# A change to a kernel

A Trainium2 kernel in raw Bass. Each change is traced through the code before it is run; then its result is given, and at the end why.

## The inputs

From the reference program:

~~~python
D_MODEL = 2048
BATCH = 1
SEQ = 256
DEPTH = 2
N_META = 16
N_A = DEPTH // 2
N_B = DEPTH - N_A
HG_KDIM = 128
HG_HEADS = D_MODEL // HG_KDIM
HG_FDIM = HG_HEADS * HG_KDIM
HG_VDIM = D_MODEL // HG_HEADS
CHUNK = 64
FOX_HEADS = 16
FOX_HDIM = D_MODEL // FOX_HEADS
Q_BLOCK = 128
EPS = 1e-6
MASK_VALUE = -1e30
DEPTH_2 = 1
D_MIX = D_MODEL
CONV_CH = D_MIX // 2
HEAD_DIM = 64
N_Q_HEADS = (D_MIX - CONV_CH) // HEAD_DIM
N_KV_HEADS = 2
GQA_GROUP = N_Q_HEADS // N_KV_HEADS
ATTN_CH = N_Q_HEADS * HEAD_DIM
KV_CH = N_KV_HEADS * HEAD_DIM
IN_COLS = 2 * CONV_CH + ATTN_CH + 2 * KV_CH
CONV_K = 31
WINDOW = 128
BLOCK = 128
ROT_DIM = HEAD_DIM // 4
ROPE_THETA = 500000.0
N_KEYS = 128
N_EXPERTS = N_KEYS * N_KEYS
PEER_HEADS = 8
PEER_KEY_DIM = 256
PEER_HALF = PEER_KEY_DIM // 2
PEER_TOPK = 16
PEER_CHUNK = 128
_drawn_inputs = setup_inputs
def setup_inputs(seed=0):
    out = dict(first_inputs(seed))
    for name, value in second_inputs(seed + 1).items():
        if name != "x":
            out[name + "_2"] = value
    return out
def setup_inputs(seed=0):
    import zlib
    import numpy as np
    out = dict(_drawn_inputs(seed))
    spreads = {}
    factors = {'gamma_lb': 3.989,
     'a_out_norm': 2.921,
     'kv_norm': 5.494,
     'fox_b_f': 3.08,
     'fox_k_norm': 7.097,
     'b_norm': 5.394,
     'b_q_norm': 7.122,
     'norm1_g_2': 9.299,
     'conv_ln_g_2': 28.96,
     'conv_ln_b_2': 30.04,
     'q_norm_g_2': 31.841,
     'k_norm_g_2': 32.836,
     'attn_sinks_2': 57.656,
     'norm2_g_2': 21.488,
     'b_in_2': 8.0,
     'conv_dw_b_2': 8.0}
    for name, (base, spread) in spreads.items():
        noise = np.random.default_rng([zlib.crc32(name.encode()), seed]).standard_normal(out[name].shape)
        drawn = base * np.exp(spread * noise) if base else spread * noise
        out[name] = __import__('jax').numpy.asarray(drawn.astype(out[name].dtype))
    for name, factor in factors.items():
        out[name] = (out[name] * factor).astype(out[name].dtype)
    return out
~~~

## The kernel

This version passes the check below. Parts that the changes do not touch are left out, as marked.

~~~python
from contextlib import ExitStack
import numpy as np
import concourse.bass as bass
from concourse import mybir
ALU = mybir.AluOpType
ACT = mybir.ActivationFunctionType
F32 = mybir.dt.float32
F32R = mybir.dt.float32r
BF16 = mybir.dt.bfloat16
U32 = mybir.dt.uint32
I32 = mybir.dt.int32
AX_X = mybir.AxisListType.X
P = 128
D = 2048
KT = D // P
META = 16
SEQ = 256
L = META + SEQ
HEADS = 16
EPS = 1e-6
NEG = -1e30
CH = 64
NCH = SEQ // CH
MID = CH // 2 - 1
# ... lines 25 to 74 left out
MASK_H = 2 * P + META
TAB_H = MASK_H + L
MASK_F = 2 * META + 3 * P
MASK_S = 3 * P
TAB_S = MASK_S + 2 * P
def constants():
# ... lines 81 to 98 left out
    reset[META::CH] = 0.0
# ... lines 100 to 108 left out
    m[:, MASK_H:TAB_H] = reset
    m[:, TAB_H + MASK_F + MASK_S:-P] = rot
    m[:, -P:] = r[:, None] // HD == r[None, :] // HD
    same = r[:, None] // CH == r[None, :] // CH
    m[:, 0:2 * P] = np.tile(same & (r[:, None] <= r[None, :]), (1, 2))
    m[:META, 2 * P:MASK_H] = r[:META, None] <= r[None, :META]
    k1, k2 = np.arange(META + P)[None, :], np.arange(L)[None, :]
    f = m[:, TAB_H:TAB_H + MASK_F]
    f[:, :META + P] = np.where(k1 <= META + r[:, None], 0.0, NEG)
    f[:, META + P:] = np.where(k2 <= META + P + r[:, None], 0.0, NEG)
# ... lines 119 to 125 left out
def static(v):
    return isinstance(v, int)
def need(eng, sem, value):
    if not static(value) or value > 0:
        eng.wait_ge(sem, value)
def within(i, n):
    return not static(i) or 0 <= i < n
class Chain:
    def __init__(self, eng, sem):
        self.eng, self.sem, self.base, self.n = eng, sem, 0, 0
# ... lines 136 to 160 left out
    def next(self):
        t = Tile.__new__(Tile)
        t.k = T_CONV if static(self.n) and self.n == T_WOUT - 1 else self.k + 1
        t.q = (self.q + 1) % 4
        t.m = self.m + (self.q == 3)
        t.n = self.n + 1
        return t
def build(nc, hT_in, params_in, consts_in, masks_in, pos_in, keys_in, w_in, u_in, v_in, out):
    with ExitStack() as ctx:
        def sem(name):
            return ctx.enter_context(nc.semaphore(name))
        def tensor(stack, name, shape, dt=F32, **kw):
            return stack.enter_context(nc.sbuf_tensor(name, shape, dt, **kw))
# ... lines 174 to 197 left out
        bank = [ctx.enter_context(nc.psum_tensor(f"bank{i}", [P, 512], F32)) for i in range(4)]
        bank_pair = [ctx.enter_context(nc.psum_tensor(f"banks{i}", [P, 2, 512], F32)) for i in (4, 6)]
        bank += [pair[:, i, :] for pair in bank_pair for i in range(2)]
        g = Named()
        with ExitStack() as st:
            (g.qr, g.fr, g.vr, g.zr, g.qs, g.fg, g.kk, g.zs, g.sq_q, g.sq_f, g.sq_z, g.logf, g.cum, g.dmid, g.dlast,
             g.e_mid, g.e_nmid, g.e_cum, g.e_last, g.qi, g.ki, g.qe, g.ks, g.osq, g.lnv, g.rn, g.on, g.mm) = (
                tensor(st, "g_" + name, [P, L]) for name in ("qr", "fr", "vr", "zr", "qs", "fg", "kk", "zs", "sq_q",
                                                             "sq_f", "sq_z", "logf", "cum", "dmid", "dlast", "e_mid",
                                                             "e_nmid", "e_cum", "e_last", "qi", "ki", "qe", "ks",
# ... lines 208 to 213 stand in the diff
            g.oml = tensor(st, "g_oml", [P, KT])
            g.tmp = tensor(st, "g_tmp", [P, 4, KT])
            g.mask = tensor(st, "g_mask", [P, TAB_H])
        f = Named()
        with ExitStack() as st:
            f.kT = tensor(st, "f_kT", [P, HEADS, L])
            f.vT = tensor(st, "f_vT", [P, HEADS, L])
            f.LF = tensor(st, "f_LF", [P, SEQ])
            f.LA = tensor(st, "f_LA", [P, SEQ], BF16)
# ... lines 223 to 227 left out
            with ExitStack() as s2:
                (f.kr, f.ksq, f.lnv, f.rn) = (
                    tensor(s2, "fk_" + name, [P, L]) for name in ("kr", "ksq", "lnv", "rn"))
                (f.fx, f.fa, f.fl, f.fF, f.ones) = (
                    tensor(s2, "ff_" + name, [HEADS, L]) for name in ("fx", "fa", "fl", "fF", "ones"))
                f.part = tensor(s2, "ff_part", [HEADS, 2, L], BF16)
            with ExitStack() as s2:
                (f.qr, f.qn, f.zr, f.zz, f.mm) = (
                    tensor(s2, "fq_" + name, [P, SEQ]) for name in ("qr", "qn", "zr", "zz", "mm"))
                f.qsq, f.zsig, f.qrn = sq2[:, 0, 0:SEQ], sq2[:, 1, 0:SEQ], root[:, 0:SEQ]
                f.vs = tensor(s2, "f_vs", [P, L])
# ... lines 239 to 245 stand in the diff
             c.half, c.cos, c.sin, c.rstd, c.ksq, c.krn) = (
                tensor(st, "c_" + name, [P, SEQ]) for name in ("gr", "ar", "sg", "kr", "vr", "v1", "k1",
                                                               "qr", "q1", "qsq", "qrn", "qn", "qf", "t1",
                                                               "half", "cos", "sin", "rstd", "ksq", "krn"))
            c.hc = tensor(st, "c_hc", [P, SEQ + TAPS - 1])
            c.acc = tensor(st, "c_acc", [P, SEQ])
            c.acc1 = tensor(st, "c_acc1", [P, SEQ])
            c.side = tensor(st, "c_side", [P, 8, SEQ])
            c.kn = tensor(st, "c_kn", [P, SEQ])
# ... lines 255 to 272 left out
        with ExitStack() as st:
# ... lines 274 to 276 left out
            with ExitStack() as s2:
                e.coef_lo = tensor(s2, "e_coef_lo", [P, 2, SEQ], F32R)
            with ExitStack() as s2:
                e.act = tensor(s2, "e_act", [P, N_ACT, SEQ])
# ... lines 281 to 304 left out
        def par(name, j=0, n=1, rows=P):
            at = PARAMS[name][0]
            return params[0:rows, bass.ds(at + j, n)]
        def con(name, rows=P):
            at, n = CONSTS[name]
            return consts[0:rows, at:at + n]
        token_at = {nc.scalar: 0, nc.vector: 0, nc.gpsimd: 0}
        def lone(eng):
            token_at[eng] = (token_at[eng] + 1) % 8
            k = 8 * list(token_at).index(eng) + token_at[eng]
            if eng is nc.scalar:
                eng.activation(token[:, k:k + 1], con("one"), ACT.Copy)
# ... lines 317 to 324 left out
        def at3(t, j, cols=slice(None)):
            return t[:, bass.ds(j, 1), cols]
# ... lines 327 to 347 left out
        preset = sem("preset")
        ones_set = sem("ones_set")
        cols_all, cols_q = slice(0, L), slice(META, L)
        block = ctx.enter_context(nc.Block())
        def split_hi(act, t):
            act.wait_ge(w_loaded[t.q], 16 * t.m + 16)
            for half in range(2):
                need(act, halves_done, 2 * t.n + half - 3 if not static(t.n) or t.n not in RESUMED else 2 * T_CONV)
                act.activation(whi[:, (2 * t.q + half) % 4, :], raw[:, t.q, half * 1024:(half + 1) * 1024],
                               ACT.Copy).then_inc(w_hi_done, 1)
        def split_lo(eng, t, half):
            eng.wait_ge(w_hi_done, 2 * t.k + half + 1)
            slot, at = (2 * t.q + half) % 4, slice(half * 1024, (half + 1) * 1024)
            eng.tensor_tensor(wlo[:, t.q, at], raw[:, t.q, at], whi[:, slot, :].bitcast(F32),
                              ALU.subtract).then_inc(w_lo_done[half], 1)
        def project(te, t, x, cols, skipped=0, ps=None, halves=(0, 1)):
            n = cols.stop - cols.start
            need(te, evacuated, t.n - 1 - skipped)
            ps = bank[t.q % 2][:, 0:n] if ps is None else ps
            for half in halves:
# ... lines 368 to 371 left out
                for k in range(8):
                    kk = half * 8 + k
                    hi, lo = whi[:, slot, k * P:(k + 1) * P], wlo[:, t.q, kk * P:(kk + 1) * P]
                    te.matmul(ps, hi, x[0][:, kk, cols], start=(kk == 0), stop=False)
                    te.matmul(ps, hi, x[1][:, kk, cols], start=False, stop=False)
                    last = te.matmul(ps, lo, x[0][:, kk, cols], start=False, stop=(kk == KT - 1))
                last.then_inc(halves_done, 1)
        RESUMED = (T_WOUT, T_WOUT + 1)
        def project_fp32(te, t, x, n, pieces=range(KT)):
# ... lines 381 to 421 left out
        def out_tensor(te, ch, spec):
            base, x, cols, _, _, _ = spec
            n = cols.stop - cols.start
            if base not in FIRST:
                te.wait_ge(x_split, SPLITS[base])
            def body(i):
                for s in range(4):
# ... lines 429 to 432 left out
                    else:
                        project(te, Tile(base, i, s), x, slice(0, n))
# ... lines 435 to 444 left out
        def out_scalar(act, ch, spec):
            base, _, cols, gain, y, _ = spec
            n = cols.stop - cols.start
            def body(i):
                for s in range(4):
                    j, t = out_steps(base, i, s)
                    if splits_next(base, j) and not split_before(base, j):
                        split_hi(act, t.next())
                    if within(j - 1, KT):
                        act.wait_ge(evacuated, t.n)
                        lone(act)
                        if base == T_BOUT:
                            act.activation(at3(y, j - 1), at3(hT, j - 1, cols), ACT.Copy, scale=par(gain, j - 1))\
                                .then_inc(xn1_done, 1)
                        else:
                            act.activation(at3(y[0], j - 1, slice(0, n)), at3(hT, j - 1, cols), ACT.Copy,
# ... lines 461 to 463 left out
                        act.activation(one3(sq2[:, (s - 1) % 2, 0:n]), at3(hT, j - 1, cols), ACT.Square)\
# ... lines 465 to 473 left out
        def out_vector(ve, ch, spec, halves):
            base, _, cols, gain, y, nroot = spec
            n = cols.stop - cols.start
            def body(i):
                for s in range(4):
                    j, t = out_steps(base, i, s)
                    if within(j - 1, KT):
                        ve.wait_ge(halves_done, 2 * t.n)
                        ve.tensor_tensor(at3(hT, j - 1, cols), one3(bank[(t.q + 3) % 4 % 2][:, 0:n]),
                                         at3(hT, j - 1, cols), ALU.add).then_inc(evacuated, 1)
# ... lines 484 to 486 left out
                    if within(j - 1, KT) and base != T_BOUT:
                        ve.wait_ge(x_hi_done, SPLITS[base] + j)
                        ve.scalar_tensor_tensor(at3(y[1], j - 1, slice(0, n)), at3(hT, j - 1, cols),
                                                par(gain, j - 1), at3(y[0], j - 1, slice(0, n)).bitcast(F32),
# ... lines 491 to 506 left out
        def out_pool(po, ch, spec, halves):
            base = spec[0]
            def body(i):
                for s in range(4):
                    if splits_next(base, 4 * i + s) and not split_before(base, 4 * i + s):
                        for half in halves:
                            split_lo(po, Tile(base, i, s).next(), half)
            ch.run(body, 0, 3, 1)
        masks_f, masks_c, masks_r = sem("masks_f"), sem("masks_c"), sem("masks_r")
        gates_done = sem("gates_done")
        fg_done = sem("fg_done")
        logf_done = sem("logf_done")
        cum_done = sem("cum_done")
        exps_done = sem("exps_done")
        factors_done = sem("factors_done")
        vT_done = sem("vT_done")
        v_done = sem("v_done")
        kT_done = sem("kT_done")
        kst_done = sem("kst_done")
# ... lines 526 to 532 stand in the diff
        osum_done = sem("osum_done")
        orn_done = sem("orn_done")
        m_done = sem("m_done")
# ... lines 536 to 546 stand in the diff
            def squares(k):
                for kk in range(4):
                    last = te.matmul(SUM[:, 0:L], con("ones"), sqi[:, 4 * k + kk, :], start=(k + kk == 0),
                                     stop=(k + kk == 6))
                return last
            def first_tile(t):
                te.wait_ge(first_sq, 1)
                squares(0)
                te.wait_ge(x_split, 8)
                project(te, t, xa, cols_all, halves=(0,))
                te.wait_ge(first_sq, 2)
                squares(1)
                te.wait_ge(x_split, SPLITS[T_HGRN])
                project(te, t, xa, cols_all, halves=(1,))
                te.wait_ge(sq_done, 2)
                squares(2)
                te.wait_ge(sq_done, 4)
                squares(3).then_inc(sum_done, 1)
            def body(h):
                t = [Tile(T_HGRN, h, s) for s in range(4)]
                p = h - 1
                if static(h) and h == 0:
# ... lines 569 to 574 stand in the diff
                    for n, cs in enumerate(tok):
                        te.transpose(B_VT[:, n * P:(n + 1) * P], g.vr[:, cs], con("ident"))
                    te.transpose(B_VT[0:META, 2 * P:3 * P], g.vr[:, 0:META], con("ident")).then_inc(vT_done, 1)
                if within(h, HEADS):
                    project(te, t[1], xa, cols_all)
                if static(h) and h == HEADS:
                    out_piece(te, T_AOUT, 0, range(0, 14))
                if within(p, HEADS):
                    te.wait_ge(factors_done, h)
                    need(te, kst_done, p)
                    te.transpose(B_KT[:, 0:P], g.ks[:, tok[0]], con("ident"))
                    te.transpose(B_KT[0:CH, P:2 * P], g.ks[:, META + P:META + P + CH], con("ident"))
                    te.transpose(B_KT[0:META, 2 * P:3 * P], g.ks[:, 0:META], con("ident")).then_inc(kT_done, 1)
# ... lines 588 to 594 stand in the diff
                    te.matmul(SUM[:, 0:L], con("ones"), g.osq[:], start=True, stop=True).then_inc(osum_done, 1)
                if within(h, HEADS):
                    project(te, t[2], xa, cols_all)
                if static(h) and h == HEADS:
                    out_piece(te, T_AOUT, 1, range(0, 6))
                if static(h) and h == HEADS + 1:
                    out_piece(te, T_AOUT, 1, range(10, 14))
                if within(p, HEADS):
                    te.wait_ge(kst_done, h)
                    te.wait_ge(v_done, h)
# ... lines 605 to 633 stand in the diff
            for k in range(4):
                act.wait_ge(hT_loaded[k], 16)
                for kk in range(4 * k, 4 * k + 4):
                    act.activation(xa[0][:, kk, :], hT[:, kk, :], ACT.Copy, scale=par("a_norm", kk))\
                        .then_inc(x_hi_done, 1)
                if k == 1:
                    split_hi(act, Tile(T_HGRN, 0, 0))
            for k in range(2, 4):
                act.activation(sqi[:, 4 * k:4 * k + 4, :], hT[:, 4 * k:4 * k + 4, :], ACT.Square)\
                    .then_inc(sq_done, 2)
            split_hi(act, Tile(T_HGRN, 0, 1))
            act.wait_ge(preset, 2)
# ... lines 646 to 649 left out
            def body(h):
                t = [Tile(T_HGRN, h, s) for s in range(4)]
                p = h - 1
                if within(h, HEADS) and not (static(h) and h == 0):
                    split_hi(act, t[0].next())
                if within(p, HEADS):
                    act.wait_ge(evacuated, 4 * p + 4)
                    act.activation(g.sq_f[:], g.fr[:], ACT.Sigmoid).then_inc(gates_done, 1)
                    act.activation(g.sq_q[:], g.qr[:], ACT.Sigmoid)
# ... lines 659 to 672 stand in the diff
                    act.activation(g.e_nmid[:], g.dmid[:], ACT.Exp, scale=-1.0)
                    act.activation(g.e_cum[:], g.cum[:], ACT.Exp)
                    act.activation(g.e_last[:], g.dlast[:], ACT.Exp, scale=-1.0).then_inc(exps_done, 1)
                if within(h, HEADS):
                    split_hi(act, t[2].next())
                if static(h) and h == HEADS:
                    split_hi(act, Tile(T_AOUT, 0, 1))
                if within(p, HEADS):
                    act.wait_ge(kT_done, h)
                    act.activation(g.kst[:, 0, :], B_KT[:, 0:P], ACT.Copy)
                    act.activation(g.kst[0:CH, 1, :], B_KT[0:CH, P:2 * P], ACT.Copy)
                    act.activation(g.kst[0:META, 2, :], B_KT[0:META, 2 * P:3 * P], ACT.Copy).then_inc(kst_done, 1)
                if within(h - 2, HEADS):
                    act.wait_ge(osum_done, h - 1)
                    ch.link(act.activation(g.lnv[:], SUM[:, 0:L], ACT.Ln, bias=con("eps"), scale=1.0 / P))
                    act.activation(g.rn[:], g.lnv[:], ACT.Exp, scale=-0.5).then_inc(orn_done, 1)
                if within(h, HEADS):
                    split_hi(act, t[3].next())
                if within(h - 2, HEADS):
                    act.wait_ge(m_done, h - 1)
                    lone(act)
                    act.activation(at3(xb[0], h - 2), one3(g.mm[:]), ACT.Copy).then_inc(mhi_done, 1)
            ch.run(body, 2, HEADS, 2)
# ... lines 696 to 702 stand in the diff
            ve.tensor_tensor(g.tmp[:, 3, :], par("gamma1", 0, KT), g.tmp[:, 0, :], ALU.subtract).then_inc(preset, 1)
            def square(k):
                ve.wait_ge(hT_loaded[k], 16)
                ve.tensor_tensor(sqi[:, 4 * k:4 * k + 4, :], hT[:, 4 * k:4 * k + 4, :], hT[:, 4 * k:4 * k + 4, :],
                                 ALU.mult).then_inc(first_sq, 1)
            square(0)
            for k in range(KT):
                if k == 8:
                    split_lo(ve, Tile(T_HGRN, 0, 0), 0)
# ... lines 712 to 727 left out
            def body(h):
# ... lines 729 to 734 left out
                if within(p, HEADS):
                    ve.wait_ge(gates_done, 2 * h - 1)
                    ch.link(ve.tensor_scalar(g.fg[:], g.sq_f[:], g.oml[:, bass.ds(p, 1)], g.lb[:, bass.ds(p, 1)],
# ... lines 738 to 740 left out
                    ve.tensor_tensor(g.qs[:], g.qr[:], g.sq_q[:], ALU.mult)
                    ve.wait_ge(logf_done, h)
                    ch.link(ve.tensor_tensor_scan(g.cum[:], g.mask[:, MASK_H:TAB_H], g.logf[:], 0.0, ALU.mult, ALU.add))
                    ve.tensor_copy(g.dmid[:, 0:META], g.cum[:, 0:META])
                    cc = chunks(g.cum)
                    ve.tensor_tensor(chunks(g.dmid), cc, cc[:, :, MID:MID + 1].broadcast_to([P, NCH, CH]),
                                     ALU.subtract)
                    ve.tensor_scalar(g.dlast[:, 0:META], g.cum[:, 0:META], g.cum[:, META - 1:META], None,
                                     ALU.subtract)
                    ve.tensor_tensor(chunks(g.dlast), cc, cc[:, :, CH - 1:CH].broadcast_to([P, NCH, CH]),
                                     ALU.subtract).then_inc(cum_done, 1)
                if within(h, HEADS):
                    evac(t[0], g.qr)
                    split_lo(ve, t[1].next(), 0)
                if within(p, HEADS):
# ... lines 756 to 766 stand in the diff
                    ve.wait_ge(att_done, h)
                    lone(ve)
                    ve.copy_predicated(g.att[:, 0:2 * P], g.mask[:, 0:2 * P].bitcast(U32), B_AT[:, 0:2 * P])
                    ve.copy_predicated(g.att[0:META, 2 * P:MASK_H], g.mask[0:META, 2 * P:MASK_H].bitcast(U32),
                                       B_AT[0:META, 2 * P:MASK_H]).then_inc(masked_done, 1)
                if within(h - 2, HEADS):
                    ve.wait_ge(orn_done, h - 1)
                    ch.link(ve.scalar_tensor_tensor(g.on[:], B_O[:, 0:L], par("a_out_norm", h - 2), g.rn[:],
                                                    ALU.mult, ALU.mult))
# ... lines 776 to 785 left out
                if within(p, HEADS):
                    ve.wait_ge(ds_done, h)
                    ch.link(ve.tensor_copy(g.state[:, 0, :], B_DS[:, 0:P]))
                    for c_ in range(1, NCH):
                        end = META + CH * c_ - 1
                        ins = ve.scalar_tensor_tensor(g.state[:, c_, :], g.state[:, c_ - 1, :],
                                                      g.e_cum[:, end:end + 1], B_DS[:, c_ * P:(c_ + 1) * P],
                                                      ALU.mult, ALU.add)
                        if c_ < NCH - 1:
                            ch.link(ins)
                    ins.then_inc(states_done, 1)
            ch.run(body, 2, HEADS, 2)
        def hgrn_pool(po, ch):
            split_lo(po, Tile(T_HGRN, 0, 0), 1)
            def body(h):
                for s in range(4):
                    split_lo(po, Tile(T_HGRN, h, s).next(), 1)
            ch.run(body, 0, HEADS, 0)
            split_lo(po, Tile(T_AOUT, 0, 1), 1)
# ... lines 805 to 829 left out
        def kv_scalar(act, ch):
            def body(i):
                for u in range(2):
                    h = 2 * i + u
                    tk, tv = Tile(T_KV, i, 2 * u), Tile(T_KV, i, 2 * u + 1)
                    if within(h, HEADS):
                        split_hi(act, tk.next())
# ... lines 837 to 840 left out
                    if within(h, HEADS):
                        lone(act)
                        act.activation(at3(xb[0], h), at3(hT, h), ACT.Copy, scale=par("b_norm", h))\
                            .then_inc(x_hi_done, 1)
                        split_hi(act, tv.next())
# ... lines 846 to 850 left out
            split_hi(act, Tile(T_QZ, 0, 0))
        def forget_scalar(act, ch):
            act.wait_ge(evacuated, T_FORGET + 1)
            ch.link(act.activation(f.fa[:], f.fx[:], ACT.Abs, bias=par("b_f", rows=HEADS)))
# ... lines 855 to 891 left out
        def forget_vector(ve, ch):
            ve.wait_ge(evacuated, T_FORGET + 1)
            ch.link(ve.tensor_scalar(f.fF[:], f.fx[:], par("b_f", rows=HEADS), 0.0, ALU.add, ALU.min))
# ... lines 895 to 906 left out
        def kv_pool(po, ch):
            po.memset(f.ones[:], 1.0).then_inc(ones_set, 1)
            def body(i):
                for s in range(4):
                    split_lo(po, Tile(T_KV, i, s).next(), 1)
            ch.run(body, 0, HEADS // 2, 0)
            split_lo(po, Tile(T_QZ, 0, 0), 1)
# ... lines 914 to 921 left out
        scores_done = sem("scores_done")
        logits_done = sem("logits_done")
        expp_done = sem("expp_done")
        probs_done = sem("probs_done")
        pt_done = sem("pt_done")
        ptc_done = sem("ptc_done")
        fo_done = sem("fo_done")
        fm_done = sem("fm_done")
        B_SC, B_PT, B_PM, B_FO = bank[3], bank[4], bank[5], bank[6]
        K0 = META + P
        GS = (slice(0, K0), slice(K0, MASK_F))
        sums_turned = sem("sums_turned")
        def qz_tensor(te, ch):
            def body(i):
                for u in range(2):
                    h = 2 * i + u
                    if within(h, HEADS):
                        project(te, Tile(T_QZ, i, 2 * u), xb, cols_q)
                    if static(h) and h == HEADS:
                        out_piece(te, T_BOUT, 0, range(0, 4))
                    if static(h) and h == HEADS + 1:
                        out_piece(te, T_BOUT, 1, range(4, 9))
                    if within(h - 2, HEADS):
                        te.wait_ge(ptc_done, h - 1)
                        need(te, fm_done, h - 2)
                        te.matmul(B_FO[:, 0:SEQ], f.pt[:, 3, :], f.pt[:, 0:2, :], start=True, stop=False)
                        te.matmul(B_FO[:, 0:SEQ], f.pm[:, 2, :], f.pm[:, 0:2, :], start=False, stop=False)
# ... lines 949 to 954 left out
                    if within(h - 1, HEADS):
# ... lines 956 to 958 left out
                        for n in range(2):
                            qs = slice(n * P, (n + 1) * P)
                            keys = slice(0, K0) if n == 0 else slice(0, L)
                            te.matmul(one3(B_SC[:, GS[n]]), f.qn[:, qs], at3(f.kT, h - 1, keys), start=True,
                                      stop=False)
                            last = te.matmul(B_SC[:, GS[n]], f.LA[:, qs], f.RA[:, keys], start=False, stop=True)
# ... lines 965 to 970 left out
                    if static(h) and h == 0:
                        te.wait_ge(fpart, 2)
                        for n in range(2):
                            last = te.transpose(B_FO[:, n * HEADS:(n + 1) * HEADS],
                                                f.fF[:, META + n * P:META + (n + 1) * P],
                                                con("ident", HEADS)[:, 0:HEADS])
                        last.then_inc(sums_turned, 1)
                    if within(h - 1, HEADS):
                        te.wait_ge(vs_done, h)
                        need(te, ptc_done, h - 1)
                        te.transpose(B_PT[:, 3 * P:4 * P], f.vs[:, META:K0], con("ident"))
                        te.transpose(B_PM[:, 3 * P:4 * P], f.vs[:, K0:L], con("ident"))
                        te.transpose(B_PM[0:META, 2 * P:3 * P], f.vs[:, 0:META], con("ident"))
# ... lines 984 to 987 left out
                        te.transpose(B_PT[:, 0:P], f.pr[:, META:K0], con("ident"))
                        te.transpose(B_PT[:, P:2 * P], f.pr[:, K0 + META:K0 + META + P], con("ident"))
                        te.transpose(B_PT[:, 2 * P:3 * P], f.pr[:, K0 + META + P:MASK_F], con("ident"))
                        te.transpose(B_PM[0:META, 0:P], f.pr[:, 0:META], con("ident"))
                        te.transpose(B_PM[0:META, P:2 * P], f.pr[:, K0:K0 + META], con("ident"))\
                            .then_inc(pt_done, 1)
            ch.run(body, 1, HEADS // 2, 1)
        def qz_scalar(act, ch):
            def body(i):
                for u in range(2):
                    h = 2 * i + u
                    if within(h, HEADS):
                        split_hi(act, Tile(T_QZ, i, 2 * u).next())
                    if static(h) and h == 0:
                        forget_scalar(act, ch)
                    if within(h - 2, HEADS):
# ... lines 1004 to 1010 stand in the diff
                        ch.link(act.activation(f.qrn, SUM[:, 0:SEQ], ACT.Ln, bias=con("eps"), scale=1.0 / P))
                        act.activation(f.qrn, f.qrn, ACT.Exp, scale=-0.5).then_inc(qrn_done, 1)
                    if within(h, HEADS):
                        split_hi(act, Tile(T_QZ, i, 2 * u + 1).next())
                        act.wait_ge(evacuated, Tile(T_QZ, i, 2 * u).n + 1)
                        act.activation(f.qsq, f.qr[:], ACT.Square).then_inc(qsq_done, 1)
                    if static(h) and h == HEADS:
                        split_hi(act, Tile(T_BOUT, 0, 1))
                    if within(h - 1, HEADS):
# ... lines 1020 to 1025 left out
                    if within(h - 2, HEADS):
                        act.wait_ge(fm_done, h - 1)
                        lone(act)
                        act.activation(at3(xa[0], h - 2, slice(0, SEQ)), one3(f.mm[:]), ACT.Copy)\
                            .then_inc(x_hi_done, 1)
            ch.run(body, 1, HEADS // 2, 1)
        def qz_vector(ve, ch):
            def body(i):
                for u in range(2):
# ... lines 1035 to 1045 left out
                    if within(h - 1, HEADS):
                        ve.wait_ge(qrn_done, h)
                        need(ve, scores_done, h - 1)
                        ve.scalar_tensor_tensor(f.qn[:], f.qr[:], f.qg[:, bass.ds(h - 1, 1)], f.qrn,
# ... lines 1050 to 1060 left out
                    if within(h - 1, HEADS):
                        ve.wait_ge(scores_done, h)
                        need(ve, pt_done, h - 1)
                        for n in range(2):
                            last = ve.scalar_tensor_tensor(f.pr[:, GS[n]], B_SC[:, GS[n]],
                                                           f.Fq[:, n, bass.ds(h - 1, 1)], f.mask[:, GS[n]],
# ... lines 1067 to 1084 left out
                    if within(h - 2, HEADS):
                        ve.wait_ge(x_hi_done, SPLITS[T_QZ] + h - 1)
                        ve.tensor_tensor(at3(xa[1], h - 2, slice(0, SEQ)), one3(f.mm[:]),
                                         at3(xa[0], h - 2, slice(0, SEQ)).bitcast(F32), ALU.subtract)\
                            .then_inc(x_split, 1)
            ch.run(body, 1, HEADS // 2, 1)
        def qz_pool(po, ch):
            def body(i):
                for u in range(2):
                    h = 2 * i + u
                    if within(h, HEADS):
                        split_lo(po, Tile(T_QZ, i, 2 * u).next(), 1)
                    if static(h) and h == 1:
                        po.wait_ge(fpart, 2)
                        po.wait_ge(kn_done, HEADS)
                    if within(h - 1, HEADS):
                        need(po, scores_done, h - 1)
                        po.tensor_tensor(f.LA[:], f.LF[:], con_onehot(h - 1).broadcast_to([P, SEQ]), ALU.mult).then_inc(aug_done, 1)
                        need(po, pt_done, h - 1)
                        po.tensor_copy(one3(f.vs[:]), at3(f.vT, h - 1)).then_inc(vs_done, 1)
                    if within(h, HEADS):
                        split_lo(po, Tile(T_QZ, i, 2 * u + 1).next(), 1)
                    if static(h) and h == HEADS:
                        split_lo(po, Tile(T_BOUT, 0, 1), 1)
                        break
            ch.run(body, 1, HEADS // 2, 1)
        def con_onehot(h):
            return consts[:, bass.ds(CONSTS["onehot"][0] + h, 1)]
# ... lines 1113 to 1134 left out
        def conv_steps(ve, k, first, part=(0, 1)):
# ... lines 1136 to 1167 left out
        def side_products(act, j):
            act.wait_ge(wt_set, j)
            need(act, acc1_done, j - 1)
            for k in range(SIDE_TAPS):
                last = act.activation(c.side[:, k, :], c.hc[:, k:k + SEQ], ACT.Copy, scale=c.wt[:, k:k + 1])
            last.then_inc(side_products_done, 1)
        def side_sum(po, j):
            po.wait_ge(side_products_done, j)
            for m, w in enumerate((4, 2, 1)):
                ins = po.tensor_tensor(c.side[:, 0:w, :], c.side[:, 0:w, :], c.side[:, w:2 * w, :], ALU.add)
                if w > 1:
                    ins.then_inc(side_step, 1)
                    po.wait_ge(side_step, 2 * (j - 1) + m + 1)
# ... lines 1181 to 1194 left out
        half_p = (slice(0, HD), slice(HD, P))
        BLOCKS = (slice(0, P), slice(P, MASK_S))
        X_ORDER = (("att", 0), ("att", 1), ("att", 2), ("att", 3), ("att", 4), ("att", 5), ("conv", 0), ("conv", 2),
                   ("att", 6), ("conv", 4), ("conv", 6), ("att", 7))
# ... lines 1199 to 1230 left out
        def swa_transposes(te, j):
# ... lines 1232 to 1237 left out
            for hh in range(2):
                for n in range(3):
                    at = slice(n * P, (n + 1) * P)
                    last = te.transpose(PS_TR[:, hh, at], c.pr[:, hh, at], con("ident"))
            last.then_inc(S.tr, 1)
        def swa_out(te, j):
# ... lines 1244 to 1246 left out
            else:
                te.wait_ge(x_split, x_count("att", j - 1))
# ... lines 1249 to 1253 left out
        def wout_piece(te, tile, k0):
# ... lines 1255 to 1259 left out
            te.wait_ge(x_split, x_count("att", k0 - 7) if k0 >= 8 else x_count("conv", k0))
# ... lines 1261 to 1353 left out
        def swa_scalar(act, ch):
# ... lines 1355 to 1372 left out
            act.activation(c.v[:], PS_V.rearrange("p (a b) -> p a b", a=2), ACT.Copy).then_inc(S.v_copy, 1)
            for s in range(1, NQ + 2):
# ... lines 1375 to 1383 left out
                if 0 <= j:
                    act.wait_ge(S.tr, j + 1)
                    need(act, S.o, j)
                    for hh in range(2):
                        last = act.activation(c.pt[:, hh, :], PS_TR[:, hh, :], ACT.Copy)
# ... lines 1389 to 1404 left out
                if s in CONV_SPLIT_AT:
                    for k in CONV_SPLIT_AT[s]:
                        act.wait_ge(S.cm, k // 2 + 1)
                        act.activation(xa[0][:, k:k + 2, 0:SEQ], c.cv[:, k:k + 2, :], ACT.Copy)\
                            .then_inc(x_hi_done, 2)
                if s in (5, 6):
                    split_hi(act, Tile(T_WOUT, 0, s - 5))
                if 0 <= j:
                    act.wait_ge(S.o, j + 1)
                    act.activation(xa[0][:, CONV_T + j, 0:SEQ], PS_O, ACT.Copy).then_inc(x_hi_done, 1)
                j = s - 1
                if j < NQ:
                    act.wait_ge(S.mx, j + 1)
                    need(act, S.tr, j)
                    for hh in range(2):
                        for n, cs in enumerate(BLOCKS):
                            act.activation(c.pr[:, hh, cs], PS_SC[:, hh, cs], ACT.Exp,
# ... lines 1422 to 1435 left out
        def swa_vector(ve, ch):
            def lo_att(j):
                ve.wait_ge(x_hi_done, x_count("att", j))
# ... lines 1439 to 1453 left out
            c1 = float(np.float32(6.28125))
            c2 = float(np.float32(two_pi - c1) - np.float32(two_pi - c1) % np.float32(2.0 ** -20))
            c3 = float(two_pi - c1 - c2)
# ... lines 1457 to 1460 left out
            for cc in (c1, c2, c3):
# ... lines 1462 to 1492 left out
            for s in range(1, NQ + 2):
# ... lines 1494 to 1501 left out
                if 0 <= j:
# ... lines 1503 to 1505 left out
                    for hh in range(2):
                        for n, cs in enumerate(BLOCKS):
                            last = ve.tensor_scalar(c.pr[:, hh, cs], c.pr[:, hh, cs], c.stat[:, hh, 10 + n:11 + n],
# ... lines 1509 to 1561 left out
        def swa_pool(po, ch):
            for k in range(CONV_T):
                side_sum(po, k + 1)
            for tile in range(2):
                for half in range(2):
                    split_lo(po, Tile(T_WOUT, 0, tile), half)
# ... lines 1568 to 1582 left out
        def route_tensor(te, ch):
            te.wait_ge(evacuated, T_PEERQ)
            def body(i):
                for s in range(TURN):
                    t, p = route_tile(i, s), s % HEAD
                    if static(i) and i + s == 0:
                        project(te, t, xb, slice(0, SEQ), skipped=2, ps=route_ps(t.q), halves=(0,))
                        out_sum(te, T_WOUT, SEQ)
                        project(te, t, xb, slice(0, SEQ), skipped=2, ps=route_ps(t.q), halves=(1,))
                    else:
                        project(te, t, xb, slice(0, SEQ), skipped=2, ps=route_ps(t.q))
# ... lines 1594 to 1608 left out
        def route_scalar(act, ch):
            def body(i):
                for s in range(TURN):
                    split_hi(act, route_tile(i, s).next())
# ... lines 1613 to 1617 left out
            for j in range(UP_FIRST[0]):
                split_hi(act, Tile(T_U[0], j // 4, j % 4).next())
# ... lines 1620 to 1623 left out
        def route_vector(ve, ch):
# ... lines 1625 to 1640 left out
            def gather(h, w):
# ... lines 1642 to 1652 left out
                ch.link(ve.tensor_reduce(dst[:, :, bass.ds(h * TOPK, TOPK)], oh4, AX_X, ALU.add))
                if w:
                    ch.link(ve.tensor_copy(r.vals[:, :, bass.ds(h * TOPK, TOPK)], r.val[:]))
# ... lines 1656 to 1716 left out
        def top8(ve, ch, src, val, idx, tile=None):
# ... lines 1718 to 1734 left out
        def route_pool(po, ch):
            def body(i):
                for s in range(TURN):
                    split_lo(po, route_tile(i, s).next(), 1)
# ... lines 1739 to 1746 left out
        def slots_tensor(te, ch):
            te.wait_ge(R.soft, 3)
            te.wait_ge(R.top, 16)
            for w, src in enumerate((e.e1, e.e2, e.gate)):
# ... lines 1751 to 1754 left out
        def slots_scalar(act, ch):
            act.wait_ge(slots_tr, 1)
            for w in range(2):
                act.activation(e.slots[:, w, :, :],
                               bank[3][:, w * SEQ:(w + 1) * SEQ].rearrange("p (a b) -> p a b", b=1)
                               .broadcast_to([P, SEQ, 2]), ACT.Copy)
            act.activation(e.slot_gate, bank[4][:, 0:SEQ], ACT.Copy).then_inc(slots_in, 1)
# ... lines 1762 to 1764 left out
        FLUSHED_AT = {b: n for n, b in enumerate((U_BANKS[FIRST_UP], 3, U_BANKS[(FIRST_UP + 1) % 4], 4,
# ... lines 1766 to 1837 left out
        def spread_in_of(act, g_, q):
# ... lines 1839 to 1843 left out
            act.activation(e.coef[:, first:SEG, q * STEP:(q + 1) * STEP],
                           S_BANKS[q % 2][:].rearrange("p (c e) -> p e c", c=STEP)[:, first:SEG, :], ACT.Copy)\
# ... lines 1846 to 1857 left out
        def first_hi(act, g_):
            act.wait_ge(coef_done, UP_BEFORE[g_] + 1)
            act.activation(e.coef_first[:], e.coef[:, 0, :], ACT.Copy).then_inc(coef_hi_done, 1)
# ... lines 1861 to 1864 left out
        def up_scalar(act, ch, g_):
            for j, (_, _, acts, _) in enumerate(up_plan(g_)):
# ... lines 1867 to 1870 left out
                if j < STATIC_UP and (g_ or j >= UP_FIRST[0]):
                    split_hi(act, Tile(T_U[g_], j // 4, j % 4).next())
# ... lines 1873 to 1880 left out
            def body(i):
                for s in range(4):
                    j, t = 4 * i + s, Tile(T_U[g_], i, s)
                    if within(j, N_UP[g_]):
                        split_hi(act, t.next())
# ... lines 1886 to 1895 left out
        def operands(ve, g_, q):
            b, at = q % 2, q + g_ * STEPS
            now = slice(q * STEP, (q + 1) * STEP)
# ... lines 1899 to 1936 left out
        def up_vector(ve, ch, g_):
# ... lines 1938 to 1945 left out
            for j, (gates, hids, _, rest) in enumerate(up_plan(g_)):
# ... lines 1947 to 2019 left out
        def down_scalar(act, ch, g_):
            def coef_hi(j, b):
                act.activation(one3(e.coef_hi[:, b, :]), at3(e.coef, j), ACT.Copy).then_inc(coef_hi_done, 1)
            act.wait_ge(coef_done, UP_BEFORE[g_] + N_UP[g_])
            def body(i):
                for s in range(4):
                    j, t = 4 * i + s, Tile(T_V[g_], i, s)
                    if within_all(t.next(), i):
                        split_hi(act, t.next())
# ... lines 2029 to 2060 left out
        def _(sp):
# ... lines 2062 to 2088 left out
            def w_tile(n):
                return w_in[bass.ds(n, 1)].rearrange("a p c -> p a c")
            weights(4, TILES, w_tile)
            for g_ in range(SEGS):
                weights(T_U[g_], T_V[g_],
                        lambda n: u_in[bass.ds(n - T_U[g_] + UP_BEFORE[g_], 1)].rearrange("a p c -> p a c"))
                weights(T_V[g_], T_V[g_] + SEG, lambda n: v_in[:, bass.ds(n - T_V[g_] + g_ * SEG, 1), :])
# ... lines 2096 to 2100 left out
        def _(te):
            ch = Chain(te, pool_chain)
            te.wait_ge(preset, 1)
# ... lines 2104 to 2116 left out
        def _(act):
# ... lines 2118 to 2136 left out
        def _(ve):
# ... lines 2138 to 2154 left out
        def _(po):
            ch = Chain(po, pool_chain)
            hgrn_pool(po, ch)
            out_pool(po, ch, OUT[0], (1,))
            kv_pool(po, ch)
            qz_pool(po, ch)
            out_pool(po, ch, OUT[1], (1,))
            swa_pool(po, ch)
            out_pool(po, ch, OUT[2], (1,))
            route_pool(po, ch)
            for j in range(UP_FIRST[0]):
                split_lo(po, Tile(T_U[0], j // 4, j % 4).next(), 1)
def kernel(**inputs):
# ... lines 2168 to 2170 left out
    def cols(v):
# ... lines 2172 to 2192 left out
    at = {**{x + i: ct[2 * k + i] for k, x in enumerate(CONV_AT) for i in range(2)},
          **{T_SWK - T_CONV + i: kvt2[i] for i in range(2)}, **{x: qt[j] for j, x in enumerate(Q_AT)}}
# ... lines 2195 to 2205 left out
    put("a_norm", cols(a["a_norm"][0]))
    put("gamma0", cols(a["gamma_lb"][0]))
    put("gamma1", cols(a["gamma_lb"][1]))
    put("a_out_norm", cols(a["a_out_norm"][0]))
    put("kv_norm", cols(a["kv_norm"]))
    put("k_norm", a["fox_k_norm"].T)
    put("b_norm", cols(a["b_norm"][0]))
    put("q_norm", a["b_q_norm"][0].T)
    put("norm1", cols(a["norm1_g_2"]))
    put("b_in", cols(np.concatenate([b2[:2 * C], q_b, b2[3 * C:]])))
    put("conv_w", a["conv_dw_w_2"].T.reshape(CONV_T, P, TAPS).transpose(1, 0, 2).reshape(P, -1))
    put("conv_b", cols(a["conv_dw_b_2"]))
    put("ln_g", cols(a["conv_ln_g_2"]))
    put("ln_b", cols(a["conv_ln_b_2"]))
    put("swq_g", np.tile(a["q_norm_g_2"], 2)[:, None])
    put("swk_g", np.tile(a["k_norm_g_2"], 2)[:, None])
    put("norm2", cols(a["norm2_g_2"]))
# ... lines 2223 to 2239 left out
~~~

## The check

Each version is built for the chip and then run in the instruction-level simulator with its race detector on. The run must end, and the outputs must be finite and agree with the reference within bounds. A version can fail by a data race, a semaphore race, a deadlock, NaN or inf, wrong values, a read of memory that it has not written, or a refusal by the build. The simulator fills memory that was never written with NaN and refuses most reads of bytes that still belong to an earlier tile.

## Change 1, to the kernel above

~~~diff
--- before.py
+++ after.py
@@ -208,6 +208,7 @@
                                                              "osq", "lnv", "rn", "on", "mm"))
             g.v = tensor(st, "g_v", [P, 3, P])
             g.kst = tensor(st, "g_kst", [P, 3, P])
+            g.vpair = tensor(st, "g_vpair", [P, 2, P])
             g.att = tensor(st, "g_att", [P, MASK_H])
             g.state = tensor(st, "g_state", [P, NCH, P])
             g.lb = tensor(st, "g_lb", [P, KT])
@@ -239,7 +240,7 @@
                 f.pr = tensor(s2, "f_pr", [P, MASK_F])
                 f.pt = tensor(s2, "f_pt", [P, 4, P])
                 f.v1 = tensor(s2, "f_v1", [P, P])
-                f.pm = tensor(s2, "f_pm", [META, 3, P])
+                f.pm = tensor(s2, "f_pm", [P, 3, P])
         c = Named()
         with ExitStack() as st:
             (c.gr, c.ar, c.sg, c.kr, c.vr, c.v1, c.k1, c.qr, c.q1, c.qsq, c.qrn, c.qn, c.qf, c.t1,
@@ -526,7 +527,6 @@
         att_done = sem("att_done")
         masked_done = sem("masked_done")
         ds_done = sem("ds_done")
-        lower_rows = sem("lower_rows")
         states_done = sem("states_done")
         o_done = sem("o_done")
         osq_done = sem("osq_done")
@@ -536,11 +536,6 @@
         mhi_done = x_hi_done
         B_VT, B_KT, B_AT, B_DS, B_O = bank[3], bank[4], bank[5], bank[6], bank[7]
         tok = [slice(META, META + P), slice(META + P, L)]
-        def span(c_):
-            if c_ == 0:
-                return slice(0, META), slice(0, META), 2
-            c1 = c_ - 1
-            return (slice(META + CH * c1, META + CH * (c1 + 1)), slice(CH * (c1 % 2), CH * (c1 % 2) + CH), c1 // 2)
         IN_ALL = 16 * 2
         def hgrn_tensor(te, ch):
             te.wait_ge(inputs_in, IN_ALL)
@@ -569,6 +564,13 @@
                     first_tile(t[0])
                 elif within(h, HEADS):
                     project(te, t[0], xa, cols_all)
+                if within(h - 2, HEADS):
+                    te.wait_ge(states_done, h - 1)
+                    for c_ in range(1, NCH + 1):
+                        cs = slice(META + CH * (c_ - 1), META + CH * c_)
+                        last = te.matmul(B_O[:, cs], g.state[:, c_ - 1, :], g.qe[:, cs], start=False,
+                                         stop=(c_ == NCH))
+                    last.then_inc(o_done, 1)
                 if within(p, HEADS):
                     te.wait_ge(evacuated, 4 * p + 3)
                     need(te, v_done, p)
@@ -588,7 +590,7 @@
                     need(te, masked_done, p)
                     for n, cs in enumerate(tok):
                         te.matmul(B_AT[:, n * P:(n + 1) * P], g.ki[:, cs], g.qi[:, cs], start=True, stop=True)
-                    te.matmul(B_AT[0:META, 2 * P:MASK_H], g.ki[:, 0:META], g.qi[:, 0:META], start=True, stop=True)\
+                    te.matmul(B_AT[:, 2 * P:MASK_H], g.ki[:, 0:P], g.qi[:, 0:META], start=True, stop=True)\
                         .then_inc(att_done, 1)
                 if within(h - 2, HEADS):
                     te.wait_ge(osq_done, h - 1)
@@ -605,29 +607,17 @@
                     need(te, states_done, p)
                     te.wait_ge(masked_done, h)
                     need(te, m_done, p)
-                    for c_ in (0, 1, 3, 2):
-                        cs, rows, n = span(c_)
-                        if c_ == 2:
-                            te.matmul(B_O[:, 0:META], g.v[0:META, 2, :], g.att[0:META, 2 * P:MASK_H], start=True,
-                                      stop=False).then_inc(lower_rows, 1)
-                            for m, cols in enumerate(tok):
-                                te.matmul(B_O[:, cols], g.v[:, m, :], g.att[:, m * P:(m + 1) * P], start=False,
-                                          stop=False)
-                            te.wait_ge(lower_rows, h)
-                        ds = te.matmul(B_DS[:, c_ * P:(c_ + 1) * P], g.kst[rows, n, :], g.v[rows, n, :],
-                                       start=True, stop=True)
-                    ds.then_inc(ds_done, 1)
+                    te.matmul(B_DS[:, 0:P], g.kst[:, 2, :], g.v[:, 2, :], start=True, stop=True)
+                    te.matmul(B_DS[:, P:3 * P], g.kst[:, 0, :], g.vpair[:], start=True, stop=True)
+                    te.matmul(B_DS[:, 3 * P:4 * P], g.kst[:, 1, :], g.v[:, 1, :], start=True, stop=True)\
+                        .then_inc(ds_done, 1)
+                    te.matmul(B_O[:, 0:META], g.v[:, 2, :], g.att[:, 2 * P:MASK_H], start=True, stop=False)
+                    for m, cols in enumerate(tok):
+                        te.matmul(B_O[:, cols], g.v[:, m, :], g.att[:, m * P:(m + 1) * P], start=False, stop=False)
                 if within(h, HEADS):
                     project(te, t[3], xa, cols_all)
                 if static(h) and h == HEADS:
                     out_piece(te, T_AOUT, 1, range(6, 10))
-                if within(p, HEADS):
-                    te.wait_ge(states_done, h)
-                    for c_ in range(1, NCH + 1):
-                        cs, _, _ = span(c_)
-                        last = te.matmul(B_O[:, cs], g.state[:, c_ - 1, :], g.qe[:, cs], start=False,
-                                         stop=(c_ == NCH))
-                    last.then_inc(o_done, 1)
             ch.run(body, 2, HEADS, 2)
         def hgrn_scalar(act, ch):
             act.wait_ge(inputs_in, IN_ALL)
@@ -659,14 +649,16 @@
                     act.activation(g.sq_z[:], g.zr[:], ACT.Sigmoid).then_inc(gates_done, 1)
                     act.wait_ge(fg_done, h)
                     act.activation(g.logf[:], g.fg[:], ACT.Ln).then_inc(logf_done, 1)
+                if within(h, HEADS):
+                    split_hi(act, t[1].next())
                 if within(h - 2, HEADS):
                     act.wait_ge(o_done, h - 1)
                     act.activation(g.osq[:], B_O[:, 0:L], ACT.Square).then_inc(osq_done, 1)
-                if within(h, HEADS):
-                    split_hi(act, t[1].next())
                 if within(p, HEADS):
                     act.wait_ge(vT_done, h)
                     act.activation(g.v[:, 0:2, :], B_VT[:, 0:2 * P].rearrange("p (a b) -> p a b", a=2), ACT.Copy)
+                    act.activation(g.vpair[0:CH, 0, :], B_VT[0:CH, 0:P], ACT.Copy)
+                    act.activation(g.vpair[CH:P, 1, :], B_VT[CH:P, 0:P], ACT.Copy)
                     act.activation(g.v[0:META, 2, :], B_VT[0:META, 2 * P:3 * P], ACT.Copy).then_inc(v_done, 1)
                     act.wait_ge(cum_done, h)
                     act.activation(g.e_mid[:], g.dmid[:], ACT.Exp)
@@ -696,7 +688,9 @@
         def chunks(ap):
             return ap[:, META:L].rearrange("p (c t) -> p c t", t=CH)
         def hgrn_vector(ve, ch):
-            ve.memset(g.att[:], 0.0).then_inc(preset, 1)
+            for t in (g.att, g.v, g.kst, g.vpair):
+                last = ve.memset(t[:], 0.0)
+            last.then_inc(preset, 1)
             ve.wait_ge(inputs_in, IN_ALL)
             ch.link(ve.tensor_tensor(g.tmp[:, 0, :], par("gamma0", 0, KT), par("gamma1", 0, KT), ALU.max))
             ve.tensor_tensor(g.tmp[:, 2, :], par("gamma0", 0, KT), g.tmp[:, 0, :], ALU.subtract)
@@ -756,11 +750,13 @@
                     ve.wait_ge(exps_done, h)
                     ve.tensor_tensor(g.ks[:], g.kk[:], g.e_last[:], ALU.mult)
                     ve.tensor_tensor(g.ki[:], g.kk[:], g.e_nmid[:], ALU.mult)
-                    ve.tensor_tensor(g.qi[:], g.qs[:], g.e_mid[:], ALU.mult)
-                    ve.tensor_tensor(g.qe[:], g.qs[:], g.e_cum[:], ALU.mult).then_inc(factors_done, 1)
+                    ve.tensor_tensor(g.qi[:], g.qs[:], g.e_mid[:], ALU.mult).then_inc(factors_done, 1)
                 if within(h, HEADS):
                     evac(t[1], g.fr)
                     split_lo(ve, t[2].next(), 0)
+                if within(p, HEADS):
+                    need(ve, o_done, p)
+                    ve.tensor_tensor(g.qe[:], g.qs[:], g.e_cum[:], ALU.mult)
                 if static(h) and h == HEADS:
                     split_lo(ve, Tile(T_AOUT, 0, 1), 0)
                 if within(p, HEADS):
@@ -1004,7 +1000,7 @@
                         act.wait_ge(pt_done, h - 1)
                         need(act, fo_done, h - 2)
                         act.activation(f.pt[:], B_PT[:].rearrange("p (a b) -> p a b", a=4), ACT.Copy)
-                        act.activation(f.pm[:], B_PM[0:META, 0:3 * P].rearrange("p (a b) -> p a b", a=3), ACT.Copy)
+                        act.activation(f.pm[0:META, :, :], B_PM[0:META, 0:3 * P].rearrange("p (a b) -> p a b", a=3), ACT.Copy)
                         act.activation(f.v1[:], B_PM[:, 3 * P:4 * P], ACT.Copy).then_inc(ptc_done, 1)
                     if within(h - 1, HEADS):
                         act.wait_ge(qsum_done, h)
~~~

### Trace

1. Hunks in order.
- New `g.vpair` [P,2,P], 1024 B per partition.
- `f.pm` goes from [META,3,P] to [P,3,P].
- Semaphore `lower_rows` and helper `span` are removed.
- The `B_O` state matmuls move from the end of iteration h to after tile 0 of iteration h+1.
- The `B_AT` meta block widens to 128 rows.
- The four row-sliced `B_DS` matmuls become three full-row ones.
- In ACT, `osq` moves after `split_hi(t[1].next())`, and two copies fill `g.vpair`.
- DVE memsets `g.att, g.v, g.kst, g.vpair` and increments `preset` on the last.
- `factors_done` moves to `qi`, and `qe` is written later, behind `o_done`.
- ACT now copies into `f.pm[0:META, :, :]`.

2. Do the full-row DS products equal the old ones? Chunk 0 uses `kst[:,2]` and `v[:,2]`; rows 16 to 127 of both come from the memset and ACT writes only `[0:META,2]`, so they add zero. Chunks 1 and 2 use `kst[:,0]` against `vpair`, where block 0 holds rows 0:64, block 1 holds rows 64:128, and the rest is zero. Chunk 3 uses `kst[:,1]`, written in rows 0:64 with zeros below. Output columns are 0:128, 128:384 and 384:512, which is 512 fp32 in one bank. Each is a single `start=True` product, so cleared bits harm nothing. Values agree.

3. Are the zeros in place before use? DVE increments `preset` once on the `g.vpair` memset and again on the `g.tmp` subtract. ACT holds `act.wait_ge(preset, 2)` before its body, and the PE reads only after `v_done` and `kst_done`, both raised by ACT. The per-head copies never touch the zero rows.

4. Meta attention: `B_AT[:, 2P:272]` gets 128 rows from `ki[:,0:P]`. `copy_predicated` still takes only rows `0:META`, so rows 16:128 of `att[:, 2P:]` stay zero from the memset. `B_O[:, 0:META]` then multiplies finite `v[:,2]` by zeros below row 16. The extra `B_AT` rows are never read.

5. `B_O` accumulation: in iteration h the meta product carries `start=True` and clears the bank's bits, then token columns 16:272 are written with `start=False`. The state products arrive in iteration h+1 with `start=False` and add there. No printed `B_O` write falls between. The next `start=True` in h+1 follows `need(te, m_done, p)`, satisfied only after DVE consumed the finished head. The partial sum survives.

6. Could the moved waits form a cycle? At h=2, after tile 0, PE waits `states_done>=1`, raised by DVE at the end of iteration 1 from `ds_done>=1`, which PE raised in iteration 1. ACT's tile-2 split needs tile 0's halves, already issued ahead of that wait. DVE writes `qe` after `need(ve, o_done, 1)`, raised by PE before tile 1. At h=17 PE waits `states_done>=16`, raised in iteration 16. At h=1 `need(…, 0)` is no wait. No cycle appears.

7. Is `qe` overwritten too early or read too soon? In iteration h PE reads head h-2's `qe`; DVE waits `o_done>=h-1`, exactly that product. Head p's `qe` is read in h+1 behind `states_done>=h`, raised later on DVE than the `qe` write. `e_cum` is rewritten by ACT only after the next `cum_done`, which DVE raises later. `g.state` is rewritten only after `ds_done>=h`, attached to a PE matmul issued after the state reads; the Trainium skill's TensorE page has matmuls start and complete in program order. All ordered.

8. `lower_rows` ordered products at different partition ranges. Every replacement spans all 128 rows, so the removed wait guards nothing printed. `osq`'s wait on `o_done>=h-1` and `osq_done` keep their counts, and `osq` is overwritten only after the PE sum of the previous head, earlier in PE order than that `o_done`.

9. Now `f.pm`. The reader is unchanged: `te.matmul(B_FO[:, 0:SEQ], f.pm[:, 2, :], f.pm[:, 0:2, :], start=False, stop=False)`. With the old shape `[:]` meant 16 partitions, so contraction ran over 16 meta rows. Now it means 128. The writer is `act.activation(f.pm[0:META, :, :], B_PM[0:META, ...])`, 16 partitions. Who writes rows 16 to 127? The new memset loop lists only `g` tensors. `kv_pool` prints a memset only for `f.ones`. No hunk adds one for `f.pm`, and a tensor of 16 rows fully overwritten by ACT had nothing below to initialise. Nothing printed writes them.

10. Could an earlier tenant have left data there? Before `f.pm` lie `kT` and `vT` (34816 B), `LF`, `LA`, other tables, then 5×1024+1088+1664+2048+512 = 10432 B of the same stack. That puts it near 49 KB into the region. The `g` set totals about 40 KB, and the `fk_` tensors reach about 43 KB; `ff_` ones cover only 16 partitions. So rows 16:128 there appear never written. Some allocation lines are left out, so the offset is approximate. Zero is not supplied in either case.

11. SBUF growth: `f.pm` costs the same bytes per partition, and `g.vpair` adds 1024 B to a region that looks smaller than `f`'s. The mask DMA waits are left out.

12. Weighing: the recurrence rewrite closes. The certain fault is the first attention head's `f.pm` matmul, taking 112 partitions that no instruction fills. It is met on every schedule at head 0, when h=2 in `qz_tensor`. Expected first failure is the read of unwritten memory; NaN in `B_FO` is the same fault's next symptom, and wrong values would follow if stale bytes lay there.

Verdict before the run: it reads memory that it has not written, or goes out of bounds (chance of passing: 4 in 100).

### Result

The version read memory that it had not written, or went out of bounds.

~~~text
RuntimeError: Attempt to read data for sbuf tensor f_pm (id: 90) accessed memory that's partially uninitialized
~~~

## Trying a fix

Step 9 of the trace found this fault: the message's sbuf tensor `f_pm` is the widened [P, 3, P] tensor, "partially uninitialized" because ACT fills only `0:META` while the `B_FO` matmul reads `f.pm[:, 2, :]` and `f.pm[:, 0:2, :]`. A repair that keeps the full-row product must supply zeros below row 16, here before ACT's first copy.

~~~diff
--- before.py
+++ after.py
@@ -1058,4 +1058,6 @@
                         ve.wait_ge(scores_done, h)
                         need(ve, pt_done, h - 1)
+                        if static(h) and h == 1:
+                            ve.memset(f.pm[:], 0.0)
                         for n in range(2):
                             last = ve.scalar_tensor_tensor(f.pr[:, GS[n]], B_SC[:, GS[n]],
~~~

DVE zeroes `f.pm` once, before the first `f.pr` write; ACT copies meta rows only behind `pt_done`, which follows those logits, so the full-row product reads zeros below row 16. The new risk is the overlap with `f.part` on 16 partitions: its reads likely end before `scores_done` reaches 1. No count or space changes. A later fault, hidden because the run stopped here, weighs more, though the recurrence traces cleanly. Chance of passing: 84 in 100.

The patched version passed the check.

The run confirms that zeros below row 16 of `f.pm` were what the failing version lacked; the patched version was not run on a chip. The patch cures the fault and gives up no part of the change. It costs one DVE memset between `scores_done` and the first `f.pr` write. The forecast's "its reads likely end before `scores_done` reaches 1" guesses at left-out lines. That `pt_done` follows the first logits, which puts the memset before ACT's copy, also rests on a PE wait in left-out lines. Slicing both `f.pm` operands to `0:META` would also mend it, but gives up the full-row product.

## Why change 1 failed

The deciding rule, that every operand byte a plain matmul reads must have been written, comes from the check. Before the change the 16-row shape protected the same matmul: its full-tensor slices named only rows that ACT fills.

A chip could give wrong values too (not run). The matmul computes `lhsT.T @ rhs` over all partitions given. Both operands hold whatever bytes are left in the 112 rows, and unless their products sum to zero the attention output changes.

The trace in hindsight. The forecast before the run was right, for the real cause, and step 9 decided it. Recounted: `kT` and `vT` take 34816 B, the later stack 10432 B, and the `g` set 40256 B, matching "about 40 KB".

Step 10 rested partly on left-out allocation lines and estimated an offset. The result settles that doubt, since the checker saw uninitialized bytes. Step 9's search for another writer was also limited to printed lines, and the message confirms it. The patched version keeps the rewritten recurrence and passes, which supports the closings in steps 2 to 8 as far as the simulator goes.

To carry over. When a tensor is widened to full partitions so that a matmul contracts over all of them, check that in both operands something writes the added rows before the first read, with finite values in both and zeros in at least one. A fill that also covers the rows of the partial writer must be ordered before that writer. A memset loop for its sibling tensors does not cover it.
